# A change to a kernel

A Trainium2 kernel in raw Bass for eight cores. Each change is traced through the code before it is run; then its result is given, and at the end why.

## The inputs

From the reference program:

~~~python
D_MODEL = 1024
BATCH = 4
SEQ = 8192
DEPTH = 1
CHUNK = 64
N_LEFT_CHUNKS = 8
BAND = (N_LEFT_CHUNKS + 1) * CHUNK
MIX_WIDTH = D_MODEL
ATTN_WIDTH = MIX_WIDTH // 2
HEAD_DIM = 64
N_HEADS = ATTN_WIDTH // HEAD_DIM
REL_CLIP = 256
POOL_WIDTH = MIX_WIDTH - ATTN_WIDTH
POOL_WINDOWS = (2, 4, 8, 16)
N_POOL_GROUPS = len(POOL_WINDOWS)
POOL_GROUP = POOL_WIDTH // N_POOL_GROUPS
IN_WIDTH = 3 * ATTN_WIDTH + POOL_WIDTH + MIX_WIDTH
EPS = 1e-6
NEG_INF = -1e30
def setup_inputs(seed: int = 0) -> dict:
    key = jax.random.key(seed)
    ks = jax.random.split(key, 12)
    f32 = jnp.float32
    x = jax.random.normal(ks[0], (BATCH, SEQ, D_MODEL), f32)
    c = jax.random.normal(ks[1], (BATCH, D_MODEL), f32)
    norm_g = 1.0 + 0.02 * jax.random.normal(ks[2], (DEPTH, D_MODEL), f32)
    w_ada = 0.5 * D_MODEL ** -0.5 * jax.random.normal(ks[3], (DEPTH, D_MODEL, 3 * D_MODEL), f32)
    b_ada = 0.02 * jax.random.normal(ks[4], (DEPTH, 3 * D_MODEL), f32)
    w_in = D_MODEL ** -0.5 * jax.random.normal(ks[5], (DEPTH, D_MODEL, IN_WIDTH), f32)
    q_norm_g = 1.0 + 0.02 * jax.random.normal(ks[6], (DEPTH, HEAD_DIM), f32)
    k_norm_g = 1.0 + 0.02 * jax.random.normal(ks[7], (DEPTH, HEAD_DIM), f32)
    rel_bias = 0.5 * jax.random.normal(ks[8], (DEPTH, N_HEADS, 2 * REL_CLIP + 1), f32)
    w_pool = POOL_GROUP ** -0.5 * jax.random.normal(ks[9], (DEPTH, N_POOL_GROUPS, POOL_GROUP, POOL_GROUP), f32)
    pool_scale = 1.0 + 0.02 * jax.random.normal(ks[10], (DEPTH, POOL_WIDTH), f32)
    w_out = MIX_WIDTH ** -0.5 * jax.random.normal(ks[11], (DEPTH, MIX_WIDTH, D_MODEL), f32)
    return {"x": x, "c": c, "norm_g": norm_g, "w_ada": w_ada, "b_ada": b_ada,
            "w_in": w_in, "q_norm_g": q_norm_g, "k_norm_g": k_norm_g,
            "rel_bias": rel_bias, "w_pool": w_pool, "pool_scale": pool_scale,
            "w_out": w_out}
~~~

## The kernel

This version passes the check below. Parts that the changes do not touch are left out, as marked.

~~~python
import numpy as np
import ml_dtypes
from contextlib import ExitStack
import concourse.bass as bass
import concourse.mybir as mybir
from concourse.bass_utils import run_bass_kernel_spmd
F32 = mybir.dt.float32
BF16 = mybir.dt.bfloat16
AF = mybir.ActivationFunctionType
ALU = mybir.AluOpType
AX = mybir.AxisListType
D = 1024
NCORES = 8
TOWN = 4096
NHALO = 4
NOWN = 32
NT = NHALO + NOWN
NSLOT = 6
XR = 4
XRR = 3
NSTG = 8
NPT = 4
NYT = 4
EPS = 1e-6
NEG = -30000.0
BQ, BK, BYT, BV, BU, BO0, BQT, BKT, BO1, BHT, BZ0, BZ1, BCV = 1, 3, 0, 2, 0, 2, 1, 3, 0, 2, 1, 3, 2
NU = 5
SEMAPHORES = (
    "c8_in", "consts_in", "wpl_in", "band_in", "gb_in", "bias_in",
# ... lines 30 to 42 stand in the diff
)
def build_program():
# ... lines 45 to 51 left out
    w_ada = din("w_ada", [D, 3 * D])
    b_ada = din("b_ada", [1, 3 * D])
    norm_g = din("norm_g", [1, D])
    w_in = din("w_in", [D, 3 * D])
# ... lines 56 to 69 left out
    with ExitStack() as st:
        def sb(name, shape, dt):
            return st.enter_context(nc.sbuf_tensor("sb_" + name, shape, dt))
        Wb = sb("Wb", [128, 8, 3 * D], BF16)
# ... lines 74 to 80 left out
        ident = sb("ident", [128, 128], BF16)
        gs_row = sb("gs", [128, D], F32)
        shift_row = sb("shift", [128, D], F32)
        gate_row = sb("gate", [128, D], F32)
        c8 = sb("c8", [128, 8], F32)
        hv = sb("hv", [128, 1], F32)
# ... lines 87 to 93 stand in the diff
        xt = [sb("xt%d" % i, [128, D], F32) for i in range(XR)]
# ... lines 95 to 101 stand in the diff
        ss = sb("ss", [128, 2], F32)
        rstd = sb("rstd", [128, 4], F32)
        ssq = [sb("ssq%d" % i, [128, 8], F32) for i in range(2)]
        rq = [sb("rq%d" % i, [128, 8], F32) for i in range(2)]
        rden = sb("rden", [128, 2, 4], F32)
        yraw = sb("yraw", [128, 512], F32)
        late = sb("late", [128, 3072], F32)
        shared = sb("shared", [128, 8192], F32)
        acc = late[:, 0:2048]
        gb_row = late[:, 2048:3072]
# ... lines 112 to 117 stand in the diff
        ps_bc = late[:, 2560:3072]
        stage = [shared[:, 1024 * i:1024 * (i + 1)] for i in range(NSTG)]
        sz = [shared[:, 1024 * i:1024 * (i + 1)] for i in range(2)]
# ... lines 121 to 132 stand in the diff
            return j >= NHALO
        def nu(j):
            return j - NHALO + 2
        def no(j):
            return j - NHALO + 1
# ... lines 138 to 149 left out
        STEPS = NT + 2
        def gated(s):
            if s == NHALO:
                return ()
            if s == NHALO + 1:
                return (s - 1, s)
            return (s,) if NHALO <= s < NT else ()
        def emitted(s):
            if s - 2 < NHALO + 4:
# ... lines 159 to 165 stand in the diff
        def _(sp):
            def stage_free(n):
# ... lines 168 to 172 left out
                elif m < 24:
                    sp.wait_ge(S["kv_cast"], m - 16 + 1)
            def staged(n, src):
                stage_free(n)
# ... lines 177 to 195 stand in the diff
            def load_x(j):
                if j >= XR:
                    sp.wait_ge(S["h_set"], j - XR + 1)
                src = xh[j * 128:(j + 1) * 128, :] if j < NHALO else xo[(j - NHALO) * 128:(j - NHALO + 1) * 128, :]
                sp.dma_start(out=xt[j % XR][:], in_=src).then_inc(S["x_in%d" % (j % XR)], 16)
            def load_xr(j):
# ... lines 202 to 204 left out
                else:
                    sp.wait_ge(S["wob_dve"], 4)
                    sp.wait_ge(S["wob_pool"], 4)
# ... lines 208 to 215 stand in the diff
            sp.dma_start(out=ident[:], in_=ident_d).then_inc(S["consts_in"], 16)
            sp.dma_start(out=hv[:], in_=hv_d).then_inc(S["consts_in"], 16)
# ... lines 218 to 220 left out
            load_x(0)
            load_x(1)
# ... lines 223 to 229 stand in the diff
            sp.dma_start(out=wst[:], in_=wpl_d).then_inc(S["wpl_in"], 16)
            sp.dma_start(out=ps_bc, in_=pscale.partition_broadcast(128)).then_inc(S["wpl_in"], 16)
# ... lines 232 to 237 left out
            sp.wait_ge(S["wps_set"], 1)
            sp.dma_start(out=gb_row[0:1, :], in_=b_ada[:, 2 * D:3 * D]).then_inc(S["gb_in"], 16)
# ... lines 240 to 250 stand in the diff
                elif n == 7:
                    sp.wait_ge(S["z_cast_act"], 1)
# ... lines 253 to 268 stand in the diff
            for j in range(10, NT + 3):
                if 10 < j < NT:
# ... lines 271 to 274 left out
        def _(pe):
            held = {}
            def take(b):
                if b in held:
                    sem, n = held.pop(b)
                    pe.wait_ge(S[sem], n)
            def turn_h(j, b):
                pe.wait_ge(S["h_set"], j + 1)
                take(b)
                for kc in range(8):
                    t = pe.transpose(out=bank_bf[b][:, kc * 128:(kc + 1) * 128], in_=hb[j % 2][:, kc * 128:(kc + 1) * 128], identity=ident[:])
# ... lines 286 to 293 stand in the diff
                    pe.wait_ge(S["q_cast"], kc // 2 + 1)
                elif j == NHALO and n >= 4:
                    pe.wait_ge(S["z_cast_act" if kc % 2 else "z_cast_dve"], kc // 2 + 1)
            def proj(j, n, b, done, reader, count):
                take(b)
                for kc in range(8):
                    weights(j, n, kc)
                    m = pe.matmul(bank[b][:, :], lhsT=hT[j % 3][:, kc, :], rhs=Wb[:, kc, n * 512:(n + 1) * 512], start=(kc == 0), stop=(kc == 7))
                m.then_inc(S[done], 1)
                held[b] = (reader, count)
            def turn_q(j):
                pe.wait_ge(S["qn_set"], no(j))
                take(BQT)
                for hp in range(4):
                    t = pe.transpose(out=bank_bf[BQT][:, hp * 128:(hp + 1) * 128], in_=qkn[(j % 2) * 2][:, hp * 128:(hp + 1) * 128], identity=ident[:])
                t.then_inc(S["q_turned"], 1)
# ... lines 310 to 320 stand in the diff
                Acur, Aprv = (Ac0, Ap0) if j == NHALO else (Ac, Ap)
                pe.wait_ge(S["u_set"], nu(j))
# ... lines 323 to 328 left out
                held[BCV] = ("ypool_set", no(j))
# ... lines 330 to 336 stand in the diff
                else:
# ... lines 338 to 348 left out
            def pv(j, u):
# ... lines 350 to 390 left out
            def summed(b, src, done, reader, count):
                take(b)
                pe.matmul(bank[b][:, :], lhsT=ones[:], rhs=src, start=True, stop=True).then_inc(S[done], 1)
                held[b] = (reader, count)
            def fold_pool():
                pe.wait_ge(S["wps_set"], 1)
                for g in range(4):
# ... lines 398 to 409 stand in the diff
            summed(1, acc[:, 512:1024], "modsum", "gs_set", 2)
            pe.wait_ge(S["acc_added"], 18)
            summed(2, acc[:, 1024:1536], "modsum", "shift_set", 1)
            summed(3, acc[:, 1536:2048], "modsum", "shift_set", 2)
            pe.wait_ge(S["consts_in"], 16 * 6)
# ... lines 415 to 428 stand in the diff
                if b is not None:
                    scores(b, 0)
# ... lines 431 to 434 left out
                if b is not None:
                    scores(b, 1)
# ... lines 437 to 469 stand in the diff
                    outp(outs[1], 0)
# ... lines 471 to 476 stand in the diff
                    pv(b, 4)
        @block.scalar
        def _(act):
            def stats(j):
# ... lines 481 to 489 stand in the diff
                    if own(j - 3):
# ... lines 491 to 501 left out
            def copy_u(j):
                act.wait_ge(S["u_mm"], nu(j))
                if nu(j) > 3:
                    act.wait_ge(S["conv_mm"], nu(j) - 3)
                act.activation(out=ub[j % 3][:], in_=bank[BU][:, :], func=AF.Copy).then_inc(S["u_set"], 1)
            def square_q(j):
# ... lines 508 to 530 stand in the diff
                    act.wait_ge(S["s_mm"], n + 1)
                else:
                    act.wait_ge(S["s_biased"], biased(j, u))
                if n >= NPT:
                    act.wait_ge(S["pv_mm"], n - NPT + 1)
                if u < 2:
                    for par in range(2):
                        for i in range(2):
                            h = 2 * (2 * u + i) + par
                            e = act.activation(out=pT[n % NPT][:, par * 512 + i * 256:par * 512 + (i + 1) * 256], in_=S_[:, par, i * 256:(i + 1) * 256], func=AF.Exp, bias=bcol[:, h:h + 1])
                    e.then_inc(S["p_set"], 1)
                else:
                    act.activation(out=pT[n % NPT], in_=sbb[(biased(j, u) - 1) % 2], func=AF.Exp).then_inc(S["p_set"], 1)
            def copy_yT(j):
                act.wait_ge(S["y_turned"], no(j))
# ... lines 546 to 582 stand in the diff
                    expo(b, 0)
                if a is not None:
                    square_q(a)
# ... lines 586 to 620 stand in the diff
                dve.wait_ge(S["x_rstd"], j + 1)
                r = rstd[:, j % 4:j % 4 + 1]
                dve.scalar_tensor_tensor(out=xt[j % XR][:], in0=xt[j % XR][:], scalar=r, in1=gs_row[:], op0=ALU.mult, op1=ALU.mult).then_inc(S["h_scaled"], 1)
            def shift_h(j):
                dve.wait_ge(S["h_scaled"], j + 1)
                dve.tensor_tensor(out=hb[j % 2][:], in0=xt[j % XR][:], in1=shift_row[:], op=ALU.add).then_inc(S["h_set"], 1)
            def halo_v(j):
                dve.wait_ge(S["v_mm"], j + 1)
                dve.tensor_scalar(out=Vaug[:, j, :, 0:64], in0=bank[BV][:, :].rearrange("p (h d) -> p h d", d=64), scalar1=hv[:, 0:1], scalar2=None, op0=ALU.mult).then_inc(S["v_halo"], 1)
                dve.tensor_copy(out=Vaug[:, j, :, 64:65], in_=hv[:, 0:1].unsqueeze(1).to_broadcast([128, 8, 1])).then_inc(S["vone_set"], 1)
            def sum_q(j):
# ... lines 632 to 643 stand in the diff
                    dve.wait_ge(S["q_turned"], no(j) - 2)
                dve.tensor_tensor(out=qkn[(j % 2) * 2][:].rearrange("p (h d) -> p h d", d=64), in0=bank[BQ][:, :].rearrange("p (h d) -> p h d", d=64),
                                  in1=rq[0][:].unsqueeze(2).to_broadcast([128, 8, 64]), op=ALU.mult).then_inc(S["qn_set"], 1)
            def norm_k(j):
# ... lines 648 to 654 stand in the diff
                if no(j) > 2:
                    dve.wait_ge(S["s_mm"], unit(j - 2, 4))
                dve.tensor_scalar(out=qT[j % 2][:].rearrange("p a b -> p (a b)"), in0=bank_bf[BQT][:, 0:512], scalar1=G[:, 0:1], scalar2=None, op0=ALU.mult).then_inc(S["qT_set"], 1)
            def gate_z(j, zi):
                b = (BZ0, BZ1)[zi]
                dve.wait_ge(S["z%d_t" % zi], no(j))
# ... lines 661 to 667 stand in the diff
                if no(j) > 2:
                    dve.wait_ge(S["y_turned"], no(j) - 2)
                dve.tensor_tensor(out=yb[j % 2][:, 512:1024], in0=bank[BCV][:, :], in1=sz[j % 2][:, 512:1024], op=ALU.mult).then_inc(S["ypool_set"], 1)
# ... lines 671 to 690 left out
            def residual(j, n):
                b = out_bank(j, n)
                i = j - NHALO
                dve.wait_ge(S["out_mm"], 2 * i + n + 1)
# ... lines 695 to 728 stand in the diff
                dve.wait_ge(S["stage_in%d" % (n % NSTG)], 16 * (n // NSTG + 1))
# ... lines 730 to 740 stand in the diff
                if n == 13:
                    dve.wait_ge(S["consts_in"], 16 * 6)
                    dve.scalar_tensor_tensor(out=G[:], in0=gq2[:], scalar=0.125, in1=gk2[:], op0=ALU.mult, op1=ALU.mult).then_inc(S["g_set"], 1)
# ... lines 744 to 746 left out
                        dve.scalar_tensor_tensor(out=gs_row[:, cs], in0=bank[i][:, :], scalar=1.0, in1=ng_bc[:, cs], op0=ALU.add, op1=ALU.mult).then_inc(S["gs_set"], 1)
            dve.wait_ge(S["gs_set"], 2)
            scale_h(0)
            for i in range(2):
                cs = slice(i * 512, (i + 1) * 512)
                dve.wait_ge(S["modsum"], i + 3)
                dve.tensor_copy(out=shift_row[:, cs], in_=bank[2 + i][:, :]).then_inc(S["shift_set"], 1)
# ... lines 754 to 783 stand in the diff
                if b is not None and b > NHALO:
# ... lines 785 to 791 left out
                if nxt is not None:
# ... lines 793 to 811 stand in the diff
                if a is not None:
# ... lines 813 to 828 left out
                for j in gated(s):
                    gate_z(j, 0)
                    if j == NHALO:
                        gate_z(j, 1)
# ... lines 833 to 860 stand in the diff
                pool.memset(pT[n % NPT][0:64, :].rearrange("p (k t q) -> p k t q", t=2, q=128)[:, :, 0, 64:128], 0.0).then_inc(S["corner_set"], 1)
            def store(j):
# ... lines 863 to 905 stand in the diff
                pool.wait_ge(S["out_st%d" % r], 16 * len([i for i in range(NOWN) if i % XRR == r]))
# ... lines 907 to 937 left out
def kernel(x, c, norm_g, w_ada, b_ada, w_in, q_norm_g, k_norm_g, rel_bias, w_pool, pool_scale, w_out):
# ... lines 939 to 948 left out
    ident = np.eye(128, dtype=np.float32).astype(bf)
# ... lines 950 to 957 left out
    for r in range(NCORES):
        b, half = r // 2, r % 2
# ... lines 960 to 976 left out
    for r in range(NCORES):
        b, half = r // 2, r % 2
        outp[b, half * TOWN:(half + 1) * TOWN] = np.asarray(res.results[r]["out"], np.float32)
    return outp
~~~

## The check

Each version is built for the chip and then run in the instruction-level simulator with its race detector on. The run must end, and the outputs must be finite and agree with the reference within bounds. A version can fail by a data race, a semaphore race, a deadlock, NaN or inf, wrong values, a read of memory that it has not written, or a refusal by the build. The simulator fills memory that was never written with NaN and refuses most reads of bytes that still belong to an earlier tile.

## Change 1, to the kernel above

~~~diff
--- before.py
+++ after.py
@@ -30,13 +30,13 @@
     "stage_in0", "stage_in1", "stage_in2", "stage_in3", "stage_in4", "stage_in5", "stage_in6", "stage_in7",
     "z_in0", "z_in1", "z_in2", "z_in3", "z_in4", "z_in5", "late_in0", "late_in1", "late_in2",
     "x_in0", "x_in1", "x_in2", "x_in3", "xr_in0", "xr_in1", "xr_in2", "out_st0", "out_st1", "out_st2",
-    "ones_set", "mhalf_set", "vones_set", "g_set", "wps_set", "acc_added", "modsum", "gs_set", "shift_set",
+    "ones_set", "eps_set", "vones_set", "g_set", "wps_set", "acc_added", "modsum", "gs_set", "shift_set",
     "kv_cast", "fold_mm", "u_cast", "q_cast", "z_cast_dve", "z_cast_act",
-    "gate_dve", "gate_act", "gate_pool", "gatesum", "gate_set", "wob_dve", "wob_pool",
-    "x_sq", "x_var", "x_rstd", "h_scaled", "h_set", "h_turned", "hT_set",
+    "gate_added", "gatesum", "gate_set", "wob_dve", "wob_pool",
+    "x_sq", "x_ln", "x_rstd", "h_scaled", "h_set", "h_turned", "hT_set",
     "v_mm", "u_mm", "q_mm", "k_mm", "z0_mm", "z1_mm",
-    "v_halo", "vone_set", "v_set", "u_set", "q_sq", "q_ssq", "q_var", "q_r", "qn_set", "k_sq", "k_ssq", "k_var", "k_r", "kn_set",
-    "q_turned", "qT_set", "k_turned", "kT_set", "z0_t", "z1_t", "z0_set", "z1_set",
+    "v_halo", "vone_set", "v_set", "u_set", "q_sq", "q_ssq", "q_ln", "q_r", "qn_set", "k_sq", "k_ssq", "k_ln", "k_r", "kn_set",
+    "q_turned", "qT_set", "k_turned", "kT_set", "z0_e", "z0_l", "z0_t", "z1_e", "z1_l", "z1_t", "z0_set", "z1_set",
     "conv_mm", "ypool_set",
     "s_mm", "s_biased", "p_set", "corner_set", "pv_mm", "den_r", "on_set", "yatt_set",
     "y_turned", "yT_set", "out_mm", "out_set",
@@ -87,7 +87,8 @@
         gq2 = sb("gq2", [128, 1], F32)
         gk2 = sb("gk2", [128, 1], F32)
         G = sb("G", [128, 1], F32)
-        mhalf = sb("mhalf", [128, 8], F32)
+        lnx = sb("lnx", [128, 1], F32)
+        lnq = [sb("lnq%d" % i, [128, 8], F32) for i in range(2)]
         ones = sb("ones", [128, 128], F32)
         kT = sb("kT", [128, NSLOT, 4, 128], BF16)
         Vaug = sb("Vaug", [128, NSLOT, 8, 66], BF16)
@@ -95,7 +96,7 @@
         xr = [sb("xr%d" % i, [128, D], F32) for i in range(XRR)]
         hb = [sb("hb%d" % i, [128, D], BF16) for i in range(2)]
         hT = [sb("hT%d" % i, [128, 8, 128], BF16) for i in range(3)]
-        sqf = [sb("sqf%d" % i, [128, 512], F32) for i in range(2)]
+        sqf = [sb("sqf%d" % i, [128, 8, 65], F32) for i in range(2)]
         qkn = [sb("qkn%d" % i, [128, 512], BF16) for i in range(4)]
         qT = [sb("qT%d" % i, [128, 4, 128], BF16) for i in range(2)]
         ub = [sb("ub%d" % i, [128, 512], BF16) for i in range(3)]
@@ -112,6 +113,7 @@
         yT = [late[:, 512 * i:512 * (i + 1)].bitcast(BF16) for i in range(NYT)]
         yb = [late[:, 2048 + 512 * i:2560 + 512 * i].bitcast(BF16) for i in range(2)]
         brow = xr[0]
+        brow2 = late[:, 2048:3072]
         ng_bc = xr[1]
         wps = xr[2][:, 0:512]
         wst = yraw
@@ -121,12 +123,12 @@
         sbb = [shared[:, 2048 + 1024 * i:3072 + 1024 * i] for i in range(2)]
         pT = [shared[:, 4096 + 512 * i:4608 + 512 * i].bitcast(BF16) for i in range(NPT)]
         zstage = [stage[0], stage[1], late[:, 0:1024], late[:, 1024:2048], stage[6], stage[7]]
-        gacc = shared[:, 7168:8192]
         ez = [shared[:, 6144 + 512 * i:6656 + 512 * i] for i in range(2)]
         O = st.enter_context(nc.psum_tensor("O", [128, 2, 512], F32))
         S_ = st.enter_context(nc.psum_tensor("Sc", [128, 2, 512], F32))
         bank = [st.enter_context(nc.psum_tensor("bank%d" % i, [128, 512], F32)) for i in range(4)]
         bank_bf = [b.bitcast(BF16) for b in bank]
+        S_bf = S_.bitcast(BF16)
         S = {n: st.enter_context(nc.semaphore(n)) for n in SEMAPHORES}
         block = st.enter_context(nc.Block())
         def own(j):
@@ -159,7 +161,9 @@
                 return {8: (4, 5), 9: (6, 7)}.get(s, ())
             return (s - 2,) if s - 2 < NT else ()
         def h_bank(j):
-            return 0 if j == 0 else 1 if j <= NHALO else BHT
+            return 0 if j <= NHALO else BHT
+        def k_bank(j):
+            return (3, 1)[j % 2] if j < NHALO else BK
         def out_bank(j, n):
             return (BO1, BO0)[n] if j in (5, 7) else (BO0, BO1)[n]
         @block.sync
@@ -177,19 +181,14 @@
                 sp.dma_start(out=stage[n % NSTG], in_=src).then_inc(S["stage_in%d" % (n % NSTG)], 16)
             def late_staged(m, src):
                 if m == 0:
-                    sp.wait_ge(S["acc_added"], 18)
                     sp.wait_ge(S["gs_set"], 2)
+                    sp.wait_ge(S["shift_set"], 2)
                 if m == 2:
                     sp.wait_ge(S["fold_mm"], 8)
                 if m >= XRR:
                     k = m - XRR
                     if k < 8:
-                        if k % 2 == 0:
-                            sp.wait_ge(S["gate_dve"], k // 2 + (2 if k else 1))
-                        elif k == 1:
-                            sp.wait_ge(S["gate_act"], 1)
-                        else:
-                            sp.wait_ge(S["gate_pool"], k // 2)
+                        sp.wait_ge(S["gate_added"], k + (2 if k else 1))
                     else:
                         sp.wait_ge(S["wob_pool" if k % 2 else "wob_dve"], (k - 8) // 2 + 1)
                 sp.dma_start(out=xr[m % XRR][:], in_=src).then_inc(S["late_in%d" % (m % XRR)], 16)
@@ -208,8 +207,7 @@
                 sp.dma_start(out=xr[i % XRR][:], in_=xo[i * 128:(i + 1) * 128, :]).then_inc(S["xr_in%d" % (i % XRR)], 16)
             sp.dma_start(out=c8[:], in_=c8_d).then_inc(S["c8_in"], 16)
             sp.dma_start(out=brow[0:1, :], in_=b_ada[:, D:2 * D]).then_inc(S["c8_in"], 16)
-            sp.dma_start(out=yraw[0:1, :], in_=b_ada[:, 0:512]).then_inc(S["c8_in"], 16)
-            sp.dma_start(out=sqf[0][0:1, :], in_=b_ada[:, 512:1024]).then_inc(S["c8_in"], 16)
+            sp.dma_start(out=brow2[0:1, :], in_=b_ada[:, 0:D]).then_inc(S["c8_in"], 16)
             for n in range(8):
                 staged(n, w_ada[n * 128:(n + 1) * 128, D:2 * D])
             sp.dma_start(out=ng_bc[:], in_=norm_g.partition_broadcast(128)).then_inc(S["consts_in"], 16)
@@ -223,7 +221,8 @@
             for n in range(8, 16):
                 staged(n, w_ada[(n - 8) * 128:(n - 7) * 128, 0:D])
             for n in range(16, 24):
-                staged(n, w_in[(n - 16) * 128:(n - 15) * 128, 512:1536])
+                k, half = (n - 16) % 4, (n - 16) // 4
+                staged(n, w_in[k * 256:(k + 1) * 256, 512 + half * 512:1024 + half * 512].rearrange("(a p) c -> p a c", p=128))
             load_x(2)
             load_x(3)
             sp.wait_ge(S["acc_added"], 18)
@@ -240,11 +239,10 @@
             sp.dma_start(out=biasT[:].rearrange("p a b -> p (a b)"), in_=biasT_d).then_inc(S["bias_in"], 16)
             for dst, src in ((Ac, Ac_d), (Ap, Ap_d), (Ac0, Ac0_d), (Ap0, Ap0_d)):
                 sp.dma_start(out=dst[:], in_=src).then_inc(S["band_in"], 16)
-            for n in range(8):
-                if n == 2:
-                    sp.wait_ge(S["gs_set"], 2)
-                    sp.wait_ge(S["shift_set"], 2)
-                elif n in (4, 5):
+            def load_gate(m):
+                late_staged(m, w_ada[m * 128:(m + 1) * 128, 2 * D:3 * D])
+            def load_z(n):
+                if n in (4, 5):
                     sp.wait_ge(S["q_cast"], n - 1)
                 elif n == 6:
                     sp.wait_ge(S["z_cast_dve"], 1)
@@ -253,16 +251,20 @@
                 else:
                     sp.wait_ge(S["fold_mm"], 8)
                 sp.dma_start(out=zstage[n % 6], in_=w_in[n * 128:(n + 1) * 128, 2048:3072]).then_inc(S["z_in%d" % (n % 6)], 16)
-                if n == 3:
-                    load_x(6)
+            for m in range(3):
+                load_gate(m)
+            load_x(6)
+            for n in range(5):
+                load_z(n)
+                load_gate(3 + n)
             load_x(7)
+            for n in range(5, 8):
+                load_z(n)
             load_x(8)
             load_x(9)
-            for m in range(8):
-                late_staged(m, w_ada[m * 128:(m + 1) * 128, 2 * D:3 * D])
-            load_x(10)
             for m in range(8, 16):
                 late_staged(m, w_out[(m - 8) * 128:(m - 7) * 128, :])
+            load_x(10)
             load_xr(NHALO)
             load_xr(NHALO + 1)
             load_xr(NHALO + 2)
@@ -286,8 +288,8 @@
                 t.then_inc(S["h_turned"], 1)
                 held[b] = ("hT_set", j + 1)
             def weights(j, n, kc):
-                if j == 0 and n in (1, 2):
-                    pe.wait_ge(S["kv_cast"], kc + 1)
+                if j == 0 and kc % 2 == 0:
+                    pe.wait_ge(S["kv_cast"], (n - 1) * 4 + kc // 2 + 1)
                 elif j == NHALO - 1 and n == 3:
                     pe.wait_ge(S["u_cast"], kc + 1)
                 elif j == NHALO and n == 0 and kc % 2 == 0:
@@ -310,11 +312,17 @@
                 held[BQT] = ("qT_set", no(j))
             def turn_k(j):
                 pe.wait_ge(S["kn_set"], j + 1)
-                take(BKT)
+                if j < NHALO:
+                    if j >= 1:
+                        pe.wait_ge(S["kT_set"], j)
+                    to = S_bf[:, 0, 0:512]
+                else:
+                    take(BKT)
+                    to = bank_bf[BKT][:, 0:512]
+                    held[BKT] = ("kT_set", j + 1)
                 for hp in range(4):
-                    t = pe.transpose(out=bank_bf[BKT][:, hp * 128:(hp + 1) * 128], in_=qkn[(j % 2) * 2 + 1][:, hp * 128:(hp + 1) * 128], identity=ident[:])
+                    t = pe.transpose(out=to[:, hp * 128:(hp + 1) * 128], in_=qkn[(j % 2) * 2 + 1][:, hp * 128:(hp + 1) * 128], identity=ident[:])
                 t.then_inc(S["k_turned"], 1)
-                held[BKT] = ("kT_set", j + 1)
             def conv(j):
                 if j == NHALO:
                     pe.wait_ge(S["band_in"], 16 * 4)
@@ -330,7 +338,9 @@
             def scores(j, u):
                 if u == 0:
                     pe.wait_ge(S["qT_set"], no(j))
-                    if no(j) > 1:
+                    if no(j) == 1:
+                        pe.wait_ge(S["kT_set"], NHALO)
+                    else:
                         pe.wait_ge(S["s_biased"], biased(j - 1, 4))
                 elif u in (1, 2):
                     pe.wait_ge(S["p_set"], unit(j, u - 1))
@@ -398,12 +408,11 @@
                     n = 24 + g
                     pe.wait_ge(S["stage_in%d" % (n % NSTG)], 16 * (n // NSTG + 1))
                 for kc in range(8):
-                    b = kc % 2
-                    take(b)
+                    if kc > 1:
+                        pe.wait_ge(S["u_cast"], kc - 1)
                     for g in range(4):
-                        m = pe.matmul(bank[b][:, g * 128:(g + 1) * 128], lhsT=stage[(24 + g) % NSTG][:, kc * 128:(kc + 1) * 128], rhs=wps[:, g * 128:(g + 1) * 128], start=True, stop=True)
+                        m = pe.matmul(O[:, kc % 2, g * 128:(g + 1) * 128], lhsT=stage[(24 + g) % NSTG][:, kc * 128:(kc + 1) * 128], rhs=wps[:, g * 128:(g + 1) * 128], start=True, stop=True)
                     m.then_inc(S["fold_mm"], 1)
-                    held[b] = ("u_cast", kc + 1)
             pe.wait_ge(S["ones_set"], 1)
             pe.wait_ge(S["acc_added"], 9)
             summed(0, acc[:, 0:512], "modsum", "gs_set", 1)
@@ -415,14 +424,15 @@
             turn_h(0, h_bank(0))
             for s in range(NHALO):
                 pe.wait_ge(S["hT_set"], s + 1)
-                proj(s, 1, BK, "k_mm", "kn_set", s + 1)
+                proj(s, 1, k_bank(s), "k_mm", "kn_set", s + 1)
                 turn_h(s + 1, h_bank(s + 1))
                 proj(s, 2, BV, "v_mm", "vone_set", s + 1)
+                if s > 0:
+                    turn_k(s - 1)
                 if s == 2:
                     fold_pool()
-                if s == NHALO - 1:
-                    proj(s, 3, BU, "u_mm", "u_set", nu(s))
-                turn_k(s)
+            proj(NHALO - 1, 3, BU, "u_mm", "u_set", 1)
+            turn_k(NHALO - 1)
             for s in range(NHALO, STEPS):
                 a, b, c, nxt = stages(s)
                 outs = emitted(s)
@@ -437,33 +447,34 @@
                     pv(b, 0)
                 if c is not None:
                     turn_y(c)
-                if s == 7:
-                    pe.wait_ge(S["gate_dve"], 5)
-                    pe.wait_ge(S["gate_pool"], 3)
-                    for i in range(2):
-                        take(2 * i)
-                        pe.matmul(bank[2 * i][:, :], lhsT=ones[:], rhs=gate_row[:, i * 512:(i + 1) * 512], start=True, stop=False)
-                        pe.matmul(bank[2 * i][:, :], lhsT=ones[:], rhs=gacc[:, i * 512:(i + 1) * 512], start=False, stop=True).then_inc(S["gatesum"], 1)
-                        held[2 * i] = ("gate_set", i + 1)
                 if a is not None:
                     proj(a, 2, BV, "v_mm", "v_set", no(a))
-                    proj(a, 3, BU, "u_mm", "u_set", nu(a))
-                if b is not None:
+                if b is not None and not outs:
                     scores(b, 2)
                     pv(b, 1)
+                if a is not None:
+                    proj(a, 3, BU, "u_mm", "u_set", nu(a))
+                if b is not None and outs:
+                    scores(b, 2)
+                    pv(b, 1)
+                if s == 5:
+                    pe.wait_ge(S["gate_added"], 9)
+                    summed(0, gate_row[:, 0:512], "gatesum", "gate_set", 1)
+                    summed(2, gate_row[:, 512:1024], "gatesum", "gate_set", 2)
                 if outs:
                     outp(outs[0], 0)
                 if a is not None:
                     turn_q(a)
-                    turn_k(a)
                 if b is not None:
                     scores(b, 3)
                     pv(b, 2)
                 if outs:
                     outp(outs[0], 1)
+                if a is not None:
+                    turn_k(a)
                 if nxt is not None:
                     turn_h(nxt, h_bank(nxt))
-                if b is not None:
+                if b is not None and outs:
                     scores(b, 4)
                     pv(b, 3)
                 if len(outs) > 1:
@@ -471,6 +482,9 @@
                     outp(outs[1], 1)
                 for j in gated(s):
                     proj(j, 4, BZ0, "z0_mm", "z0_set", no(j))
+                    if b is not None and not outs and j == gated(s)[0]:
+                        scores(b, 4)
+                        pv(b, 3)
                     proj(j, 5, BZ1, "z1_mm", "z1_set", no(j))
                     conv(j)
                 if b is not None:
@@ -481,9 +495,27 @@
                 act.wait_ge(S["x_in%d" % (j % XR)], 16 * (j // XR + 1))
                 if j >= 2:
                     act.wait_ge(S["h_turned"], j - 1)
-                if j >= 1:
-                    act.wait_ge(S["x_rstd"], j)
                 act.activation(out=hb[j % 2][:], in_=xt[j % XR][:], func=AF.Square, scale=1.0 / 32, accum_out=ss[:, 0:1]).then_inc(S["x_sq"], 1)
+                act.wait_ge(S["x_sq"], j + 1)
+                act.activation(out=lnx[:], in_=ss[:, 0:1], func=AF.Ln, bias=EPS).then_inc(S["x_ln"], 1)
+                if j >= 4:
+                    act.wait_ge(S["h_scaled"], j - 3)
+                act.wait_ge(S["x_ln"], j + 1)
+                act.activation(out=rstd[:, j % 4:j % 4 + 1], in_=lnx[:], func=AF.Exp, scale=-0.5).then_inc(S["x_rstd"], 1)
+            def norm_q(j):
+                act.wait_ge(S["q_ssq"], no(j))
+                act.activation(out=lnq[0][:], in_=ssq[0][:], func=AF.Ln).then_inc(S["q_ln"], 1)
+                act.wait_ge(S["q_ln"], no(j))
+                if no(j) > 1:
+                    act.wait_ge(S["qn_set"], no(j) - 1)
+                act.activation(out=rq[0][:], in_=lnq[0][:], func=AF.Exp, scale=-0.5).then_inc(S["q_r"], 1)
+            def norm_k(j):
+                act.wait_ge(S["k_ssq"], j + 1)
+                act.activation(out=lnq[1][:], in_=ssq[1][:], func=AF.Ln).then_inc(S["k_ln"], 1)
+                act.wait_ge(S["k_ln"], j + 1)
+                if j > 0:
+                    act.wait_ge(S["kn_set"], j)
+                act.activation(out=rq[1][:], in_=lnq[1][:], func=AF.Exp, scale=-0.5).then_inc(S["k_r"], 1)
             def copy_hT(j):
                 act.wait_ge(S["h_turned"], j + 1)
                 if j >= 3:
@@ -508,23 +540,27 @@
                 act.wait_ge(S["q_mm"], no(j))
                 if no(j) > 1:
                     act.wait_ge(S["q_ssq"], no(j) - 1)
-                act.activation(out=sqf[0][:], in_=bank[BQ][:, :], func=AF.Square, scale=0.125).then_inc(S["q_sq"], 1)
+                act.activation(out=sqf[0][:, :, 0:64], in_=bank[BQ][:, :].rearrange("p (h d) -> p h d", d=64), func=AF.Square, scale=0.125).then_inc(S["q_sq"], 1)
             def square_k(j):
                 act.wait_ge(S["k_mm"], j + 1)
                 if j > 0:
                     act.wait_ge(S["k_ssq"], j)
-                act.activation(out=sqf[1][:], in_=bank[BK][:, :], func=AF.Square, scale=0.125).then_inc(S["k_sq"], 1)
-            def tanh_z(j, zi):
+                act.activation(out=sqf[1][:, :, 0:64], in_=bank[k_bank(j)][:, :].rearrange("p (h d) -> p h d", d=64), func=AF.Square, scale=0.125).then_inc(S["k_sq"], 1)
+            def sigmoid_z(j, zi):
                 b = (BZ0, BZ1)[zi]
                 act.wait_ge(S["z%d_mm" % zi], no(j))
                 if no(j) > 1:
                     act.wait_ge(S["z%d_set" % zi], no(j) - 1)
-                act.activation(out=ez[zi], in_=bank[b][:, :], func=AF.Tanh, scale=0.5).then_inc(S["z%d_t" % zi], 1)
+                act.activation(out=ez[zi], in_=bank[b][:, :], func=AF.Exp, scale=-1.0).then_inc(S["z%d_e" % zi], 1)
+                act.wait_ge(S["z%d_e" % zi], no(j))
+                act.activation(out=ez[zi], in_=ez[zi], func=AF.Ln, bias=1.0).then_inc(S["z%d_l" % zi], 1)
+                act.wait_ge(S["z%d_l" % zi], no(j))
+                act.activation(out=ez[zi], in_=ez[zi], func=AF.Exp, scale=-1.0).then_inc(S["z%d_t" % zi], 1)
             def copy_kT(j):
                 act.wait_ge(S["k_turned"], j + 1)
                 if j >= NSLOT:
                     act.wait_ge(S["s_mm"], unit(j - 2, 4))
-                act.activation(out=kT[:, j % NSLOT].rearrange("p a b -> p (a b)"), in_=bank_bf[BKT][:, 0:512], func=AF.Copy).then_inc(S["kT_set"], 1)
+                act.activation(out=kT[:, j % NSLOT].rearrange("p a b -> p (a b)"), in_=S_bf[:, 0, 0:512] if j < NHALO else bank_bf[BKT][:, 0:512], func=AF.Copy).then_inc(S["kT_set"], 1)
             def expo(j, u):
                 n = unit(j, u) - 1
                 if u < 2:
@@ -546,37 +582,40 @@
                 if no(j) > NYT:
                     act.wait_ge(S["out_mm"], 2 * (no(j) - NYT))
                 act.activation(out=yT[j % NYT], in_=bank_bf[BYT][:, :], func=AF.Copy).then_inc(S["yT_set"], 1)
-            def cast_kv():
-                for kc in range(8):
-                    n = 16 + kc
+            def cast_kv(half):
+                for i in range(4 * half, 4 * half + 4):
+                    n = 16 + i
+                    k, c0 = i % 4, 512 + i // 4 * 512
                     act.wait_ge(S["stage_in%d" % (n % NSTG)], 16 * (n // NSTG + 1))
-                    act.activation(out=Wb[:, kc, 512:1536], in_=stage[n % NSTG], func=AF.Copy).then_inc(S["kv_cast"], 1)
+                    act.activation(out=Wb[:, 2 * k:2 * k + 2, c0:c0 + 512], in_=stage[n % NSTG].rearrange("p (a c) -> p a c", a=2), func=AF.Copy).then_inc(S["kv_cast"], 1)
             def cast_u():
                 for kc in range(8):
                     act.wait_ge(S["fold_mm"], kc + 1)
-                    act.activation(out=Wb[:, kc, 1536:2048], in_=bank[kc % 2][:, :], func=AF.Copy).then_inc(S["u_cast"], 1)
-            def gate_part(s, kc):
-                if s == NHALO + 2:
-                    act.wait_ge(S["late_in%d" % (kc % XRR)], 16 * (kc // XRR + 1))
-                    act.activation(out=gacc if kc == 1 else xr[kc % XRR][:], in_=xr[kc % XRR][:], func=AF.Copy, scale=c8[:, kc:kc + 1]).then_inc(S["gate_act"], 1)
+                    act.activation(out=Wb[:, kc, 1536:2048], in_=O[:, kc % 2, :], func=AF.Copy).then_inc(S["u_cast"], 1)
             def cast_z(s, kc):
                 if s == (NHALO if kc == 1 else NHALO + 1):
                     act.wait_ge(S["z_in%d" % (kc % 6)], 16 * (kc // 6 + 1))
                     act.activation(out=Wb[:, kc, 2048:3072], in_=zstage[kc % 6], func=AF.Copy).then_inc(S["z_cast_act"], 1)
             stats(0)
             stats(1)
-            cast_kv()
+            cast_kv(0)
             copy_hT(0)
+            stats(2)
+            cast_kv(1)
             act.wait_ge(S["consts_in"], 16 * 6)
             for s in range(NHALO):
                 square_k(s)
                 copy_hT(s + 1)
+                norm_k(s)
+                if s < 3:
+                    stats(s + 3)
+                if s > 0:
+                    copy_kT(s - 1)
                 if s == 2:
                     cast_u()
-                stats(s + 2)
                 if s == NHALO - 1:
                     copy_u(s)
-                copy_kT(s)
+                    copy_kT(s)
             for s in range(NHALO, STEPS):
                 a, b, c, nxt = stages(s)
                 if b is not None:
@@ -586,35 +625,35 @@
                     square_k(a)
                 if c is not None:
                     copy_yT(c)
+                if a is not None:
+                    norm_q(a)
                 if b is not None:
                     expo(b, 1)
-                gate_part(s, 1)
+                if a is not None:
+                    norm_k(a)
                 if a is not None:
                     copy_v(a)
                 cast_z(s, 3)
-                gate_part(s, 3)
                 if s + 2 < NT:
                     stats(s + 2)
                 if a is not None:
                     copy_u(a)
                 cast_z(s, 5)
-                gate_part(s, 5)
                 if b is not None:
                     expo(b, 2)
+                if b is not None:
+                    expo(b, 3)
                 if a is not None:
                     copy_kT(a)
-                if b is not None:
-                    expo(b, 3)
                 if nxt is not None:
                     copy_hT(nxt)
                 cast_z(s, 1)
                 cast_z(s, 7)
-                gate_part(s, 7)
                 if b is not None:
                     expo(b, 4)
                 for j in gated(s):
-                    tanh_z(j, 0)
-                    tanh_z(j, 1)
+                    sigmoid_z(j, 0)
+                    sigmoid_z(j, 1)
         @block.vector
         def _(dve):
             def scale_h(j):
@@ -632,12 +671,12 @@
                 dve.wait_ge(S["q_sq"], no(j))
                 if no(j) > 1:
                     dve.wait_ge(S["q_r"], no(j) - 1)
-                dve.tensor_reduce(out=ssq[0][:], in_=sqf[0][:].rearrange("p (h d) -> p h d", d=64), axis=AX.X, op=ALU.add).then_inc(S["q_ssq"], 1)
+                dve.tensor_reduce(out=ssq[0][:], in_=sqf[0][:], axis=AX.X, op=ALU.add).then_inc(S["q_ssq"], 1)
             def sum_k(j):
                 dve.wait_ge(S["k_sq"], j + 1)
                 if j > 0:
                     dve.wait_ge(S["k_r"], j)
-                dve.tensor_reduce(out=ssq[1][:], in_=sqf[1][:].rearrange("p (h d) -> p h d", d=64), axis=AX.X, op=ALU.add).then_inc(S["k_ssq"], 1)
+                dve.tensor_reduce(out=ssq[1][:], in_=sqf[1][:], axis=AX.X, op=ALU.add).then_inc(S["k_ssq"], 1)
             def norm_q(j):
                 dve.wait_ge(S["q_r"], no(j))
                 if no(j) > 2:
@@ -648,7 +687,7 @@
                 dve.wait_ge(S["k_r"], j + 1)
                 if j >= 2:
                     dve.wait_ge(S["k_turned"], j - 1)
-                dve.tensor_tensor(out=qkn[(j % 2) * 2 + 1][:].rearrange("p (h d) -> p h d", d=64), in0=bank[BK][:, :].rearrange("p (h d) -> p h d", d=64),
+                dve.tensor_tensor(out=qkn[(j % 2) * 2 + 1][:].rearrange("p (h d) -> p h d", d=64), in0=bank[k_bank(j)][:, :].rearrange("p (h d) -> p h d", d=64),
                                   in1=rq[1][:].unsqueeze(2).to_broadcast([128, 8, 64]), op=ALU.mult).then_inc(S["kn_set"], 1)
             def scale_qT(j):
                 dve.wait_ge(S["q_turned"], no(j))
@@ -661,7 +700,7 @@
                 if no(j) > 2:
                     dve.wait_ge(S["ypool_set"], no(j) - 2)
                     dve.wait_ge(S["on_set"], no(j) - 2)
-                dve.scalar_tensor_tensor(out=sz[j % 2][:, zi * 512:(zi + 1) * 512], in0=ez[zi], scalar=1.0, in1=bank[b][:, :], op0=ALU.add, op1=ALU.mult).then_inc(S["z%d_set" % zi], 1)
+                dve.tensor_tensor(out=sz[j % 2][:, zi * 512:(zi + 1) * 512], in0=bank[b][:, :], in1=ez[zi], op=ALU.mult).then_inc(S["z%d_set" % zi], 1)
             def y_pool(j):
                 dve.wait_ge(S["conv_mm"], no(j))
                 dve.wait_ge(S["z1_set"], no(j))
@@ -695,34 +734,33 @@
                 dve.wait_ge(S["xr_in%d" % (i % XRR)], 16 * (i // XRR + 1))
                 xs = xr[i % XRR][:, n * 512:(n + 1) * 512]
                 dve.tensor_tensor(out=xs, in0=bank[b][:, :], in1=xs, op=ALU.add).then_inc(S["out_set"], 1)
-            def cast_q():
-                for i in range(4):
-                    n = 28 + i
-                    dve.wait_ge(S["stage_in%d" % (n % NSTG)], 16 * (n // NSTG + 1))
-                    dve.tensor_copy(out=Wb[:, 2 * i:2 * i + 2, 0:512], in_=stage[n % NSTG].rearrange("p (a c) -> p a c", a=2)).then_inc(S["q_cast"], 1)
             def cast_z(kc):
                 dve.wait_ge(S["z_in%d" % (kc % 6)], 16 * (kc // 6 + 1))
                 dve.tensor_copy(out=Wb[:, kc, 2048:3072], in_=zstage[kc % 6]).then_inc(S["z_cast_dve"], 1)
             def gate_sum(kc):
                 dve.wait_ge(S["late_in%d" % (kc % XRR)], 16 * (kc // XRR + 1))
                 if kc == 0:
-                    dve.tensor_scalar(out=gate_row[:], in0=xr[kc % XRR][:], scalar1=c8[:, 0:1], scalar2=None, op0=ALU.mult).then_inc(S["gate_dve"], 1)
+                    dve.tensor_scalar(out=gate_row[:], in0=xr[kc % XRR][:], scalar1=c8[:, 0:1], scalar2=None, op0=ALU.mult).then_inc(S["gate_added"], 1)
+                    dve.wait_ge(S["gb_in"], 16)
+                    dve.wait_ge(S["gate_added"], 1)
+                    dve.tensor_tensor(out=gate_row[0:1, :], in0=gate_row[0:1, :], in1=gb_row[0:1, :], op=ALU.add).then_inc(S["gate_added"], 1)
                 else:
-                    dve.wait_ge(S["gate_dve"], kc // 2 + 1)
-                    dve.scalar_tensor_tensor(out=gate_row[:], in0=xr[kc % XRR][:], scalar=c8[:, kc:kc + 1], in1=gate_row[:], op0=ALU.mult, op1=ALU.add).then_inc(S["gate_dve"], 1)
-            def gate_bias():
-                dve.wait_ge(S["gb_in"], 16)
-                dve.wait_ge(S["gate_dve"], 1)
-                dve.tensor_tensor(out=gate_row[0:1, :], in0=gate_row[0:1, :], in1=gb_row[0:1, :], op=ALU.add).then_inc(S["gate_dve"], 1)
+                    dve.wait_ge(S["gate_added"], kc + 1)
+                    dve.scalar_tensor_tensor(out=gate_row[:], in0=xr[kc % XRR][:], scalar=c8[:, kc:kc + 1], in1=gate_row[:], op0=ALU.mult, op1=ALU.add).then_inc(S["gate_added"], 1)
+            def gate_half(n):
+                dve.wait_ge(S["gatesum"], n + 1)
+                dve.tensor_copy(out=gate_row[:, n * 512:(n + 1) * 512], in_=bank[2 * n][:, :]).then_inc(S["gate_set"], 1)
+            def cast_q():
+                for i in range(4):
+                    n = 28 + i
+                    dve.wait_ge(S["stage_in%d" % (n % NSTG)], 16 * (n // NSTG + 1))
+                    dve.tensor_copy(out=Wb[:, 2 * i:2 * i + 2, 0:512], in_=stage[n % NSTG].rearrange("p (a c) -> p a c", a=2)).then_inc(S["q_cast"], 1)
             def fold_gate(kc):
                 m = 8 + kc
                 dve.wait_ge(S["late_in%d" % (m % XRR)], 16 * (m // XRR + 1))
                 dve.tensor_tensor(out=Wob[:, kc, :], in0=xr[m % XRR][:], in1=gate_row[:], op=ALU.mult).then_inc(S["wob_dve"], 1)
-            def gate_half(n):
-                dve.wait_ge(S["gatesum"], n + 1)
-                dve.tensor_scalar(out=gate_row[:, n * 512:(n + 1) * 512], in0=bank[2 * n][:, :], scalar1=0.5, scalar2=None, op0=ALU.mult).then_inc(S["gate_set"], 1)
             dve.memset(ones[:], 1.0).then_inc(S["ones_set"], 1)
-            dve.wait_ge(S["c8_in"], 16 * 4)
+            dve.wait_ge(S["c8_in"], 16 * 3)
             for n in range(16):
                 part, kc = n // 8, n % 8
                 a = acc[:, part * D:(part + 1) * D]
@@ -730,11 +768,8 @@
                 if kc == 0:
                     dve.tensor_scalar(out=a, in0=stage[n % NSTG], scalar1=c8[:, 0:1], scalar2=None, op0=ALU.mult).then_inc(S["acc_added"], 1)
                     dve.wait_ge(S["acc_added"], part * 9 + 1)
-                    if part == 0:
-                        dve.tensor_tensor(out=a[0:1, :], in0=a[0:1, :], in1=brow[0:1, :], op=ALU.add).then_inc(S["acc_added"], 1)
-                    else:
-                        dve.tensor_tensor(out=a[0:1, 0:512], in0=a[0:1, 0:512], in1=yraw[0:1, :], op=ALU.add)
-                        dve.tensor_tensor(out=a[0:1, 512:1024], in0=a[0:1, 512:1024], in1=sqf[0][0:1, :], op=ALU.add).then_inc(S["acc_added"], 1)
+                    b = brow2 if part else brow
+                    dve.tensor_tensor(out=a[0:1, :], in0=a[0:1, :], in1=b[0:1, :], op=ALU.add).then_inc(S["acc_added"], 1)
                 else:
                     dve.wait_ge(S["acc_added"], part * 9 + kc + 1)
                     dve.scalar_tensor_tensor(out=a, in0=stage[n % NSTG], scalar=c8[:, kc:kc + 1], in1=a, op0=ALU.mult, op1=ALU.add).then_inc(S["acc_added"], 1)
@@ -754,30 +789,39 @@
             dve.wait_ge(S["shift_set"], 2)
             shift_h(0)
             dve.wait_ge(S["vones_set"], 1)
+            scale_h(1)
+            shift_h(1)
             for s in range(NHALO):
-                scale_h(s + 1)
-                shift_h(s + 1)
+                sum_k(s)
                 if s == 1:
                     dve.wait_ge(S["wpl_in"], 16 * 2)
                     dve.tensor_tensor(out=wps, in0=wst[:], in1=ps_bc, op=ALU.mult).then_inc(S["wps_set"], 1)
-                sum_k(s)
+                if s < 3:
+                    scale_h(s + 2)
+                    shift_h(s + 2)
                 norm_k(s)
                 halo_v(s)
             cast_q()
+            gate_sum(0)
+            gate_sum(1)
             def set_up(s, k):
-                if (s == 4 and k == 7) or (s == 5 and k in (2, 4, 6)):
-                    cast_z(k % 7)
-                if s == 5 and k == 7:
-                    gate_sum(0)
-                    gate_bias()
-                if s == 6 and k in (2, 4, 6):
-                    gate_sum(k)
-                if s == 7 and k == 0:
+                if s == 4 and k >= 3:
+                    gate_sum(k - 1)
+                if s == 4 and k == 7:
+                    cast_z(0)
+                if s == 5 and k == 0:
+                    gate_sum(7)
+                if s == 5 and k in (2, 5, 6):
+                    cast_z({2: 2, 5: 4, 6: 6}[k])
+                if s == 5 and k == 4:
                     gate_half(0)
                     gate_half(1)
-                    dve.wait_ge(S["gate_set"], 2)
-                if s == 7 and k % 2 == 1:
-                    fold_gate(k - 1)
+                if s == 6 and k in (1, 5):
+                    if k == 1:
+                        dve.wait_ge(S["gate_set"], 2)
+                    fold_gate(k // 4 * 2)
+                if s == 7 and k in (1, 5):
+                    fold_gate(4 + k // 4 * 2)
             for s in range(NHALO, STEPS):
                 a, b, c, nxt = stages(s)
                 outs = emitted(s)
@@ -793,19 +837,19 @@
                     scale_h(nxt)
                 set_up(s, 0)
                 if a is not None:
+                    sum_k(a)
                     norm_q(a)
-                    sum_k(a)
                 set_up(s, 1)
                 if nxt is not None:
                     shift_h(nxt)
                 set_up(s, 2)
-                if a is not None:
-                    norm_k(a)
-                set_up(s, 3)
                 if b is not None:
                     if b == NHALO:
                         dve.wait_ge(S["bias_in"], 16)
                     add_bias(b, 2)
+                set_up(s, 3)
+                if a is not None:
+                    norm_k(a)
                 set_up(s, 4)
                 if outs:
                     residual(outs[0], 0)
@@ -833,28 +877,6 @@
                         y_pool(j)
         @block.gpsimd
         def _(pool):
-            def x_rstd(j):
-                pool.wait_ge(S["x_sq"], j + 1)
-                if j >= 4:
-                    pool.wait_ge(S["h_scaled"], j - 3)
-                r = rstd[:, j % 4:j % 4 + 1]
-                pool.tensor_scalar(out=r, in0=ss[:, 0:1], scalar1=EPS, scalar2=None, op0=ALU.add).then_inc(S["x_var"], 1)
-                pool.wait_ge(S["x_var"], j + 1)
-                pool.tensor_tensor(out=r, in0=r, in1=mhalf[:, 0:1], op=ALU.pow).then_inc(S["x_rstd"], 1)
-            def q_rstd(j):
-                pool.wait_ge(S["q_ssq"], no(j))
-                if no(j) > 1:
-                    pool.wait_ge(S["qn_set"], no(j) - 1)
-                pool.tensor_scalar(out=rq[0][:], in0=ssq[0][:], scalar1=EPS, scalar2=None, op0=ALU.add).then_inc(S["q_var"], 1)
-                pool.wait_ge(S["q_var"], no(j))
-                pool.tensor_tensor(out=rq[0][:], in0=rq[0][:], in1=mhalf[:], op=ALU.pow).then_inc(S["q_r"], 1)
-            def k_rstd(j):
-                pool.wait_ge(S["k_ssq"], j + 1)
-                if j > 0:
-                    pool.wait_ge(S["kn_set"], j)
-                pool.tensor_scalar(out=rq[1][:], in0=ssq[1][:], scalar1=EPS, scalar2=None, op0=ALU.add).then_inc(S["k_var"], 1)
-                pool.wait_ge(S["k_var"], j + 1)
-                pool.tensor_tensor(out=rq[1][:], in0=rq[1][:], in1=mhalf[:], op=ALU.pow).then_inc(S["k_r"], 1)
             def corner(j, u):
                 n = unit(j, u) - 1
                 pool.wait_ge(S["p_set"], n + 1)
@@ -863,43 +885,28 @@
                 i = j - NHALO
                 pool.wait_ge(S["out_set"], 2 * (i + 1))
                 pool.dma_start(out=out[i * 128:(i + 1) * 128, :], in_=xr[i % XRR][:]).then_inc(S["out_st%d" % (i % XRR)], 16)
-            def gate_sum(kc):
-                pool.wait_ge(S["gate_act"], kc // 2 + 1)
-                if kc > 3:
-                    pool.wait_ge(S["gate_pool"], kc // 2 - 1)
-                pool.tensor_tensor(out=gacc, in0=xr[kc % XRR][:], in1=gacc, op=ALU.add).then_inc(S["gate_pool"], 1)
             def fold_gate(kc):
                 m = 8 + kc
                 pool.wait_ge(S["late_in%d" % (m % XRR)], 16 * (m // XRR + 1))
                 pool.tensor_tensor(out=Wob[:, kc, :], in0=xr[m % XRR][:], in1=gate_row[:], op=ALU.mult).then_inc(S["wob_pool"], 1)
             def set_up(s, k):
-                if s == 6 and k > 1:
-                    gate_sum(k)
-                if s == 7:
+                if s == 6:
                     if k == 1:
                         pool.wait_ge(S["gate_set"], 2)
                     fold_gate(k)
+                if s == 7:
+                    fold_gate(k + 4)
             pool.memset(Vaug[:].rearrange("p a b c -> p (a b c)"), 1.0).then_inc(S["vones_set"], 1)
-            pool.memset(mhalf[:], -0.5).then_inc(S["mhalf_set"], 1)
-            pool.wait_ge(S["mhalf_set"], 1)
-            x_rstd(0)
-            x_rstd(1)
-            for s in range(STEPS):
+            for i in range(2):
+                pool.memset(sqf[i][:, :, 64:65], EPS).then_inc(S["eps_set"], 1)
+            for s in range(NHALO, STEPS):
                 a, b, c, nxt = stages(s)
                 if b is not None:
                     corner(b, 0)
-                if a is not None and own(a):
-                    q_rstd(a)
+                if b is not None:
+                    corner(b, 1)
                 set_up(s, 1)
-                if a is not None:
-                    k_rstd(a)
                 set_up(s, 3)
-                if b is not None:
-                    corner(b, 1)
-                set_up(s, 5)
-                if s + 2 < NT:
-                    x_rstd(s + 2)
-                set_up(s, 7)
                 for j in emitted(s):
                     store(j)
             for r in range(XRR):
~~~

### Trace

1. The diff, hunk by hunk.
 - Semaphores: `mhalf_set`, `gate_dve/act/pool` and the `*_var` names go. `eps_set`, `gate_added`, `x_ln`, `q_ln`, `k_ln`, `z*_e` and `z*_l` come.
 - Buffers: `mhalf` becomes `lnx` and `lnq`; `sqf` grows to [128, 8, 65]; `brow2` aliases `late[:, 2048:3072]`; `gacc` goes; `S_bf` is added.
 - Banks: `h_bank` is 0 up to `NHALO`; `k_bank` alternates 3 and 1 in the halo.
 - SP: gate loads wait on `gate_added`; the k/v weights arrive in half blocks; gate and z loads interleave; `load_x(10)` moves last.
 - PE: `weights`, `turn_k` (halo output in `Sc`), the first `scores`, `fold_pool` (into `O`), the prologue, and the placement of gatesum, u, scores and z.
 - ACT: rsqrt by Ln and Exp, sigmoid by Exp/Ln/Exp, squares into columns 0:64, split `cast_kv`, no `gate_part`.
 - DVE: the reduce covers all 65 columns; gate accumulation, `set_up` and the prologue order change.
 - Pool: the rstd helpers go; two EPS memsets of `sqf` column 64 come; folds move to s = 6 and 7.

2. Start-up bias rows. Three DMAs raise `c8_in` (c8, brow, brow2), and DVE waits `16 * 3`. `brow2` shares bytes with `ps_bc` and `gb_row`. The `wst`/`ps_bc` loads follow `sp.wait_ge(S["acc_added"], 18)`, and the `brow2` add is increment 11. The `gb_row` load follows `wps_set`. The aliases are ordered.

3. k/v weights. `cast_kv(0)` casts kc pairs (0,1) to (6,7) of columns 512:1024, then `cast_kv(1)` casts columns 1024:1536. PE waits `(n - 1) * 4 + kc // 2 + 1`: n=1 gives 1..4 and n=2 gives 5..8, matching. `staged(24+)` still needs one `kv_cast` per slot. Closed.

4. ACT prologue. Could `stats(2)` ahead of `cast_kv(1)` lock up? It needs `x_in2`, whose load follows `staged(23)`, which depends only on accumulation, and `h_turned` ≥ 1, which `copy_hT(0)` already awaited. At s=0, `stats(3)` needs `h_turned` ≥ 2; PE reaches `turn_h(1)` after `proj(0,1)`, and `copy_hT(1)` comes before that stats call. `norm_k(0)` needs `k_ssq` 1 from DVE, which first does h for j=1. No cycle. Within `stats`, `x_sq` and `x_ln` waits separate the write of `ss` from its read and that of `lnx` from its read.

5. The `sqf` padding column. The writer is Pool:
 `pool.memset(Vaug[:]..., 1.0).then_inc(S["vones_set"], 1)`
 `pool.memset(sqf[i][:, :, 64:65], EPS).then_inc(S["eps_set"], 1)` for i = 0, 1.
 The reader is DVE: `dve.tensor_reduce(out=ssq[1][:], in_=sqf[1][:], ...)`, which reads 8 x 65 columns, 64 included. ACT's `square_k` writes only `sqf[1][:, :, 0:64]`, so only Pool supplies column 64.

6. What orders that pair? `sum_k(0)` waits `k_sq` ≥ 1, raised by ACT after `k_mm`. In front of it, DVE has `dve.wait_ge(S["vones_set"], 1)`. That is raised by the Vaug memset, the first of Pool's three, and says nothing about the two after it. The name `eps_set` is in the semaphore list and at the memset, and in no wait among the added lines. Could an omitted line wait on it? Omitted lines are unchanged, and the earlier version has no such semaphore, so no unchanged line can use it.

7. Could another chain order it? A Pool signal issued after the memsets would be needed. Pool's next work is in `for s in range(NHALO, STEPS)`: `corner_set`, `wob_pool` and `out_st`. The former rstd loop began at s=0 and gave `x_rstd` and `k_r` from Pool, but ACT now raises both. So in the whole halo prologue (s = 0..3) no engine waits on anything Pool does after the Vaug memset. `sum_k(0)` at s=0 is unordered with the memset of `sqf[1]`. For `sqf[0]`, `sum_q(4)` waits only `q_sq`; Pool's first corner needs b = 4, at s=5, so that pair is unordered too.
 The Trainium skill's architecture page states that engines run in parallel and synchronise only through semaphores, and that unsynchronised access to one memory is a real hazard. The memsets may well finish early in time, which would give the right values, but nothing orders them.

8. Remaining places: gate chain. `gate_sum(0)` raises 1 and 2, and kc raises kc + 2, ending at 9. `load_gate(3)` waits 1, m=4 waits 3, m=7 waits 6, which `gate_sum(4)` raises at s=4, k=5. m=10 waits 9, raised by `gate_sum(7)` at s=5, k=0. PE's `gate_added` ≥ 9 at s=5 precedes `gate_half` at k=4. `load_z(6)` needs `cast_z(0)` at s=4, k=7. No cycle.

9. Folds. DVE `fold_gate` gets 0 and 2 at s=6, then 4 and 6 at s=7; Pool gets 1, 3, 5, 7. `late_staged(15)` waits `wob_dve` 3, given at s=7, k=1, so `load_x(10)` after it is released before `stats(10)` at s=8. Closed.

10. PSUM. Halo `turn_k` writes `Sc` after `kT_set` ≥ j, and the first `scores` waits `kT_set` ≥ 4. `fold_pool` alternates `O[:, 0]` and `O[:, 1]`, and `u_cast` ≥ kc - 1 frees the bank two trips back. At s=5 `summed(0, ...)` and `summed(2, ...)` take banks 0 and 2 through `held`. These hold on the printed lines.

11. Operands. `activation(..., func=AF.Ln, bias=EPS)` uses a constant bias. The skill's ScalarE page allows immediate bias; how the builder carries 1e-6 is not shown, and lines 45 to 51 are left out. It remains a small doubt about a refusal. The growth of `sqf` is 32 bytes per buffer per partition.

12. Ranking. The missing wait on `eps_set` holds on every schedule, and is met at the first `sum_k(0)`: Pool's write and DVE's read of `sqf[1][:, :, 64:65]` have no ordering edge. No deadlock was found ahead of it. The forecast is a data race reported at that reduction; a build refusal over the constant bias is the lesser alternative.

Verdict before the run: it fails with a data race (chance of passing: 5 in 100).

### Result

The version failed with a data race.

~~~text
RaceCondition: Single-core race (core 0)
READ(sb_sqf1) without proper synchronization with prior op WRITE(sb_sqf1) which is Pool instruction #7, but this READ is only synchronized with Pool instructions through #5.
Prior Instruction I-11701 :  PL Memset out=[dt.float32@sb_sqf1_set+64:[[520, 128], [65, 8]]] mode=Const constant=897988541  update:S[eps_set]++1
Current Instruction I-9881 : DVE TensorReduce out=[dt.float32@sb_ssq1_set:[[8, 128], [1, 8]]] in=[dt.float32@sb_sqf1_set:[[520, 128], [65, 8], [1, 65]]] op=AluOpType.add axis=AxisListType.X  update:S[k_ssq]++1
~~~

## Trying a fix

Steps 5 to 7 of the trace found this fault. The message's WRITE, Pool instruction #7, is the EPS memset of `sqf[1]` that raises `S[eps_set]`; its READ is `sum_k(0)`, the DVE reduction into `sb_ssq1`. No wait covers `eps_set`. One DVE wait for both memsets, before the first reduction, has to be supplied.

~~~diff
--- before.py
+++ after.py
@@ -790,4 +790,5 @@
             shift_h(0)
             dve.wait_ge(S["vones_set"], 1)
+            dve.wait_ge(S["eps_set"], 2)
             scale_h(1)
             shift_h(1)
~~~

Each memset raises `eps_set` by one and nothing lowers it, so a count of 2 proves that both columns are written, before every `sum_k` and `sum_q`. Pool waits on nothing before these memsets, so the new wait cannot deadlock. ACT writes only columns 0:64. The remaining risk is a second fault that the first hid: a race in the reordered halo or gate chain, or wrong values from the Ln and Exp path. Chance of passing: 77 in 100.

The patched version passed the check.

The run confirms the added wait in the simulator with its race detector on; the patched version was not run on a chip. The patch cures the fault for both `sqf` buffers and keeps the whole change. The wait stands before `scale_h(1)` and `shift_h(1)`, which do not read `sqf`, so it gives up their freedom to precede the memsets; directly before `sum_k(0)` would also do.

## Why change 1 failed

The deciding rule is from the Trainium skill's architecture page: engines run in parallel and synchronise only through semaphores, unsynchronised access being a real hazard. Before the change the reduction read only columns that ACT had written, and `k_sq` or `q_sq` ordered those. A chip is exposed: a late memset would let DVE sum stale bytes in place of EPS.

The trace in hindsight. The forecast was right, and steps 5 to 7 decided it.

One phrase of step 1 is wrong, without effect on the forecast: `load_x(10)` moves behind the `w_out` loads, not last, since `load_xr(NHALO)` and later loads still follow it. Step 6's inference about omitted lines holds, since `eps_set` is a new name.

Step 11's doubt about `bias=EPS` is settled for the build: the first version already reached the race detector, and the patched version keeps the line and passed. Steps 2 to 4 and 8 to 10 raised no second fault, and the pass with one added line agrees with them for the simulator.

To carry over. When a constant is moved into a padding column filled by another engine, find, before the first read, a wait on that fill's own semaphore or on a signal that is itself ordered after the fill; a wait on an earlier instruction of the same engine does not cover it, least of all when later signals from that engine are removed in the same change.
